# Respacing of the attention head start times in the hand-written schedule

A Trainium2 kernel in Tile, reviewed for correctness before it was run.

## The reference

~~~python
import math
import jax, jax.numpy as jnp
from jax import lax
import numpy as np
D_MODEL = 1024
BATCH = 1
SEQ = 512
DEPTH = 2
HEAD_DIM = 64
N_HEADS_DSWA = 8
DSWA_GROUPS = ((128, 1), (512, 4), (2048, 16))
N_HEADS_DIFF = 4
DIFF_VDIM = 2 * HEAD_DIM
WIDTH_DSWA = N_HEADS_DSWA * HEAD_DIM
WIDTH_DIFF = N_HEADS_DIFF * DIFF_VDIM
MIX_WIDTH = WIDTH_DSWA + WIDTH_DIFF
IN_SPLITS = (WIDTH_DSWA,) * 4 + (WIDTH_DIFF,) * 4
IN_COLS = sum(IN_SPLITS)
ROPE_THETA = 500000.0
ROPE_DIM = HEAD_DIM // 4
PLE_DIM = 256
Q_BLOCK = 128
RMS_EPS = 1e-6
SUBLN_EPS = 1e-5
kernel_name = "hymba_dswa_diffattn_ple"
def rmsnorm(x, g, eps=RMS_EPS):
    xf = x.astype(jnp.float32)
    y = xf * lax.rsqrt(jnp.mean(xf * xf, axis=-1, keepdims=True) + eps)
    return (y * g.astype(jnp.float32)).astype(x.dtype)
def rope_partial(x, pos):
    half = ROPE_DIM // 2
    inv = jnp.power(ROPE_THETA, -jnp.arange(half, dtype=jnp.float32) * (2.0 / ROPE_DIM))
    ang = pos.astype(jnp.float32)[:, None] * inv[None, :]
    cos, sin = jnp.cos(ang), jnp.sin(ang)
    xr = x[..., :ROPE_DIM].astype(jnp.float32)
    x1, x2 = xr[..., :half], xr[..., half:]
    rot = jnp.concatenate([x1 * cos - x2 * sin, x2 * cos + x1 * sin], axis=-1).astype(x.dtype)
    return jnp.concatenate([rot, x[..., ROPE_DIM:]], axis=-1)
def dilated_window_group(q, k, v, window, dilation):
    b, h, s, dh = q.shape
    w = window // dilation
    unit = w * dilation
    sp = -(-s // unit) * unit
    L = sp // dilation
    nb = L // w
    def to_blocks(t):
        t = jnp.pad(t, ((0, 0), (0, 0), (0, sp - s), (0, 0)))
        t = t.reshape(b, h, L, dilation, dh).swapaxes(2, 3)
        return t.reshape(b, h, dilation, nb, w, dh)
    def with_prev(t):
        prev = jnp.pad(t[:, :, :, :-1], ((0, 0), (0, 0), (0, 0), (1, 0), (0, 0), (0, 0)))
        return jnp.concatenate([prev, t], axis=4)
    qb = to_blocks(q)
    kc = with_prev(to_blocks(k))
    vc = with_prev(to_blocks(v))
    sc = jnp.einsum('bhrnqd,bhrnkd->bhrnqk', qb, kc).astype(jnp.float32) * (dh ** -0.5)
    i = jnp.arange(w)[:, None]
    j = jnp.arange(2 * w)[None, :]
    dist = w + i - j
    band = (dist >= 0) & (dist <= w)
    mask = band[None] & ((jnp.arange(nb)[:, None, None] > 0) | (j >= w)[None])
    sc = jnp.where(mask, sc, -jnp.inf)
    m = jnp.max(sc, axis=-1, keepdims=True)
    e = jnp.exp(sc - m)
    den = jnp.sum(e, axis=-1)
    o = jnp.einsum('bhrnqk,bhrnkd->bhrnqd', e, vc.astype(jnp.float32)) / den[..., None]
    lse = m[..., 0] + jnp.log(den)
    def from_blocks(t):
        rest = t.shape[5:]
        t = t.reshape((b, h, dilation, L) + rest).swapaxes(2, 3)
        return t.reshape((b, h, sp) + rest)[:, :, :s]
    return from_blocks(o), from_blocks(lse)
def dilated_attention(q, k, v):
    outs, lses = [], []
    for window, dilation in DSWA_GROUPS:
        o, lse = dilated_window_group(q, k, v, window, dilation)
        outs.append(o)
        lses.append(lse)
    wts = jax.nn.softmax(jnp.stack(lses, axis=0), axis=0)
    return jnp.sum(wts[..., None] * jnp.stack(outs, axis=0), axis=0).astype(q.dtype)
def diff_attention(q, k, v, lam, lambda_init, subln_gain):
    b, h, _, s, dh = q.shape
    nq = s // Q_BLOCK
    qb = q.reshape(b, h, 2, nq, Q_BLOCK, dh).transpose(3, 0, 1, 2, 4, 5)
    kpos = jnp.arange(s)
    def block(args):
        qblk, idx = args
        qpos = idx * Q_BLOCK + jnp.arange(Q_BLOCK)
        sc = jnp.einsum('bhcqd,bhckd->bhcqk', qblk, k).astype(jnp.float32) * (dh ** -0.5)
        causal = kpos[None, :] <= qpos[:, None]
        pr = jax.nn.softmax(jnp.where(causal, sc, -jnp.inf), axis=-1)
        a = pr[:, :, 0] - lam * pr[:, :, 1]
        return jnp.einsum('bhqk,bhkd->bhqd', a.astype(v.dtype), v)
    o = lax.map(block, (qb, jnp.arange(nq)))
    o = o.transpose(1, 2, 0, 3, 4).reshape(b, h, s, DIFF_VDIM)
    return rmsnorm(o, subln_gain, SUBLN_EPS) * (1.0 - lambda_init)
def hybrid_layer(h, p_i, layer_idx, norm_gain, w_in, w_out, lq1, lk1, lq2, lk2,
                 subln_gain, ple_norm_gain, w_ple_gate, w_ple):
    b, s, _ = h.shape
    pos = jnp.arange(s)
    u = rmsnorm(h, norm_gain) @ w_in
    qa, ka, va, ga, qd, kd, vd, gd = jnp.split(u, list(np.cumsum(IN_SPLITS)[:-1]), axis=-1)
    def heads_a(t):
        return t.reshape(b, s, N_HEADS_DSWA, HEAD_DIM).transpose(0, 2, 1, 3)
    qa_h = rope_partial(heads_a(qa), pos)
    ka_h = rope_partial(heads_a(ka), pos)
    oa = dilated_attention(qa_h, ka_h, heads_a(va))
    oa = oa.transpose(0, 2, 1, 3).reshape(b, s, WIDTH_DSWA)
    def heads_b(t):
        return t.reshape(b, s, N_HEADS_DIFF, 2, HEAD_DIM).transpose(0, 2, 3, 1, 4)
    qd_h = rope_partial(heads_b(qd), pos)
    kd_h = rope_partial(heads_b(kd), pos)
    vd_h = vd.reshape(b, s, N_HEADS_DIFF, DIFF_VDIM).transpose(0, 2, 1, 3)
    lambda_init = 0.8 - 0.6 * math.exp(-0.3 * layer_idx)
    lam = (jnp.exp(jnp.sum(lq1.astype(jnp.float32) * lk1.astype(jnp.float32)))
           - jnp.exp(jnp.sum(lq2.astype(jnp.float32) * lk2.astype(jnp.float32)))
           + lambda_init)
    od = diff_attention(qd_h, kd_h, vd_h, lam, lambda_init, subln_gain)
    od = od.transpose(0, 2, 1, 3).reshape(b, s, WIDTH_DIFF)
    y = jnp.concatenate([oa * jax.nn.silu(ga), od * jax.nn.silu(gd)], axis=-1) @ w_out
    h = h + y
    gate = jax.nn.sigmoid(rmsnorm(h, ple_norm_gain) @ w_ple_gate)
    return h + (p_i @ w_ple) * gate
def setup_inputs(seed: int = 0) -> dict:
    key = jax.random.key(seed)
    ks = jax.random.split(key, 16)
    f32 = jnp.float32
    nrm = lambda k, shape, scale: jax.random.normal(k, shape, f32) * scale
    return {
        "x": nrm(ks[0], (BATCH, SEQ, D_MODEL), 1.0),
        "p": nrm(ks[1], (DEPTH, BATCH, SEQ, PLE_DIM), 1.0),
        "attn_norm_gain": 1.0 + nrm(ks[2], (DEPTH, D_MODEL), 0.02),
        "w_in": nrm(ks[3], (DEPTH, D_MODEL, IN_COLS), D_MODEL ** -0.5),
        "w_out": nrm(ks[4], (DEPTH, MIX_WIDTH, D_MODEL), MIX_WIDTH ** -0.5),
        "lambda_q1": nrm(ks[5], (DEPTH, HEAD_DIM), 0.1),
        "lambda_k1": nrm(ks[6], (DEPTH, HEAD_DIM), 0.1),
        "lambda_q2": nrm(ks[7], (DEPTH, HEAD_DIM), 0.1),
        "lambda_k2": nrm(ks[8], (DEPTH, HEAD_DIM), 0.1),
        "subln_gain": 1.0 + nrm(ks[9], (DEPTH, DIFF_VDIM), 0.02),
        "ple_norm_gain": 1.0 + nrm(ks[10], (DEPTH, D_MODEL), 0.02),
        "w_ple_gate": nrm(ks[11], (DEPTH, D_MODEL, D_MODEL), D_MODEL ** -0.5),
        "w_ple": nrm(ks[12], (DEPTH, PLE_DIM, D_MODEL), 0.5 * PLE_DIM ** -0.5),
        "final_norm_gain": 1.0 + nrm(ks[13], (D_MODEL,), 0.02),
    }
def reference(x, p, attn_norm_gain, w_in, w_out, lambda_q1, lambda_k1, lambda_q2,
              lambda_k2, subln_gain, ple_norm_gain, w_ple_gate, w_ple, final_norm_gain):
    h = x
    for i in range(DEPTH):
        h = hybrid_layer(h, p[i], i, attn_norm_gain[i], w_in[i], w_out[i],
                         lambda_q1[i], lambda_k1[i], lambda_q2[i], lambda_k2[i],
                         subln_gain[i], ple_norm_gain[i], w_ple_gate[i], w_ple[i])
    return rmsnorm(h, final_norm_gain)
_drawn_inputs = setup_inputs
def setup_inputs(seed=0):
    import zlib
    import numpy as np
    out = dict(_drawn_inputs(seed))
    spreads = {}
    factors = {'attn_norm_gain': 3.275,
     'subln_gain': 6.817,
     'ple_norm_gain': 8.0,
     'final_norm_gain': 2.745}
    for name, (base, spread) in spreads.items():
        noise = np.random.default_rng([zlib.crc32(name.encode()), seed]).standard_normal(out[name].shape)
        drawn = base * np.exp(spread * noise) if base else spread * noise
        out[name] = __import__('jax').numpy.asarray(drawn.astype(out[name].dtype))
    for name, factor in factors.items():
        out[name] = (out[name] * factor).astype(out[name].dtype)
    return out
~~~

## The kernel before

This version passed the check below.

~~~python
import bisect
import math
import numpy as np
import concourse.bass as bass
from concourse import mybir
from concourse.masks import make_identity
F32 = mybir.dt.float32
F32R = mybir.dt.float32r
AF = mybir.ActivationFunctionType
OP = mybir.AluOpType
PSUM = bass.MemoryType.PSUM
DRAM = bass.MemoryType.DRAM
D = 1024
S = 512
DEPTH = 2
HD = 64
PLE = 256
T = S // 128
KB = D // 128
ROPE_THETA = 500000.0
ROPE_DIM = 16
NEG = -1.0e30
EPS = 1e-6
SUB_EPS = 1e-5
QOFF = [0, 128, 384, 768]
UNITS = 48
def const_tables():
    half = ROPE_DIM // 2
    inv = np.power(np.float32(ROPE_THETA),
                   -np.arange(half, dtype=np.float32) * np.float32(2.0 / ROPE_DIM)).astype(np.float32)
    ang = (np.arange(S, dtype=np.float32)[:, None] * inv[None, :]).astype(np.float32)
    cos, sin = np.cos(ang).T, np.sin(ang).T
    c = np.ones((128, S), np.float32)
    s = np.zeros((128, S), np.float32)
    for h in (0, 64):
        c[h:h + half] = cos
        c[h + half:h + ROPE_DIM] = cos
        s[h:h + half] = -sin
        s[h + half:h + ROPE_DIM] = sin
    r = np.arange(128)[:, None]
    k = np.arange(512)[None, :]
    dist = 384 + r - k
    mult = (((dist >= 0) & (dist <= 128)).astype(np.int64) + ((dist >= 0) & (dist % 4 == 0))
            + ((dist >= 0) & (dist % 16 == 0)))
    ma = np.where(mult > 0, 8.0 * np.log(np.maximum(mult, 1)), NEG).astype(np.float32)
    md = np.where(dist >= 0, 0.0, NEG).astype(np.float32)
    return np.ascontiguousarray(np.stack([c, s, ma, md], axis=1))
class Plan:
    def __init__(self):
        self.pieces, self.items = [], []
    def pe(self, t, us, f, *a):
        self.pieces.append((t, len(self.pieces), us, f, a))
    def at(self, t, us, f, *a):
        self.items.append((t, us, f, a))
    def run(self):
        clock, places, times, todo = 0.0, [], [], []
        for t, n, us, f, a in sorted(self.pieces, key=lambda x: x[:2]):
            todo.append((clock, 0, n, f, a))
            places.append(t)
            clock += us
            times.append(clock)
        for n, (t, us, f, a) in enumerate(self.items):
            i = bisect.bisect_right(places, t)
            todo.append(((times[i - 1] if i else 6.0 * t) + us, 1, n, f, a))
        for _, _, _, f, a in sorted(todo, key=lambda x: x[:3]):
            f(*a)
SEQ = ["vd", "d0", "d1", "va", "a0", "a1", "gd", "ga", "o0", "o1", "p0", "p1"]
QD = [7.6, 8.6, 9.6, 10.6, 11.6, 12.6, 13.6, 14.6]
QA = [19.6, 20.6, 21.6, 22.6, 23.6, 24.6, 25.6, 26.6]
LT, LP, LO = 1.5, 2.15, 1.3
PASSES = ((0, 0), (0, 1), (1, 0))
TO = [0, 512, 896, 1152]
def trunk(tc, x, p, attn_gain, w_in, w_out, lq1, lk1, lq2, lk2, subln, ple_gain, w_gate, w_ple,
          final_gain, tables, out):
    nc = tc.nc
    x2 = x.rearrange("b s d -> (b s) d")
    out2 = out.rearrange("b s d -> (b s) d")
    ACT, DVE, POOL, mm = nc.scalar, nc.vector, nc.gpsimd, nc.tensor.matmul
    with tc.tile_pool(name="sb", bufs=1) as sb, tc.tile_pool(name="ps", bufs=1, space=PSUM) as psp, \
            tc.tile_pool(name="dr", bufs=1, space=DRAM) as drp:
        XY = [sb.tile([128, 16 * 512], F32R, name=f"xy{i}") for i in range(2)]
        NPAIR = 5
        RING = sb.tile([128, NPAIR, 2, 2, 512], F32R, name="ring")
        NSTG = 3
        STG = sb.tile([128, NSTG, 2, 512], F32, name="stg")
        QK = sb.tile([128, 2, 6, 512], F32R, name="qk")
        NT = sb.tile([128, 3, 512], F32R, name="nt")
        FR = sb.tile([128, 12 * 512], F32, name="fr")
        PT = sb.tile([128, 2, 1280], F32R, name="pt")
        OF = sb.tile([128, 8, 512], F32, name="of")
        MISC = sb.tile([128, 3, 512], F32, name="misc")
        CT = sb.tile([128, 4, 512], F32, name="ct")
        IDT = sb.tile([128, 128], F32, name="idt")
        ST = sb.tile([128, 192], F32, name="st")
        hsave = drp.tile([S, D], F32, name="hsave")
        BANK = [psp.tile([128, 512], F32, name=f"b{i}") for i in range(8)]
        C, SN, MA, MD = (CT[:, i, :] for i in range(4))
        NHALF = ST[:, 0:4]
        LAM = [ST[:, 4 + l:5 + l] for l in range(DEPTH)]
        GSUB = [ST[:, 8 + l:9 + l] for l in range(DEPTH)]
        SS = ST[:, 16:32]
        RS = ST[:, 32:36]
        VAR = ST[:, 36:40]
        DST = ST[:, 40:56]
        HST = ST[:, 64:128]
        GROW = MISC[0:1, 1:3, :].rearrange("p a n -> p (a n)")
        FRB = FR.rearrange("p (b n) -> p b n", n=512)
        def H(t, h):
            return FRB[:, 2 * t + h, :]
        def HT(t):
            return FR[:, 1024 * t:1024 * (t + 1)]
        def XN(t, h):
            return FRB[:, 8 + 2 * (t % 2) + h, :]
        PB = [FR[:, 1280 * i:1280 * (i + 1)] for i in range(3)]
        RT = [[FR[:, 3840 + 1024 * i + 512 * j:3840 + 1024 * i + 512 * (j + 1)] for j in range(2)]
              for i in range(2)]
        def UT(reg, lo, kb):
            return XY[reg][:, (8 * lo + kb) * 512:(8 * lo + kb + 1) * 512]
        def UT4(reg, lo, k0, t):
            v = XY[reg][:, (8 * lo + k0) * 512:(8 * lo + k0 + 4) * 512]
            return v.rearrange("p (k n) -> p k n", n=512)[:, :, t * 128:(t + 1) * 128]
        def VD(reg, j):
            return XY[reg][:, j * 1024:(j + 1) * 1024].rearrange("p (h s d) -> p h s d", h=4, s=2)
        def VA(reg, j):
            return XY[reg][:, 4096 + j * 1024:4096 + (j + 1) * 1024].rearrange(
                "p (h s d) -> p h s d", h=8, s=2)
        GN = [OF[:, 2 * i:2 * i + 2, :].rearrange("p a n -> p (a n)") for i in range(2)]
        PTF = OF[:, 4:6, :]
        TH = [OF[:, 6 + i, :] for i in range(2)]
        PLT = [PT[:, i, 0:1024].rearrange("p (k n) -> p k n", k=2) for i in range(2)]
        plan = Plan()
        at, pe = plan.at, plan.pe
        nbank = [0]
        NWARM = 11
        def bank():
            nbank[0] += 1
            return BANK[2 + (nbank[0] - 1) % 6]
        def move(dst, src):
            nc.sync.dma_start(dst.bitcast(F32), src.bitcast(F32))
        loads = []
        def add_pair(t, us, src, hi, lo, eng):
            loads.append((t, us, src, hi, lo, eng))
        def stage(n):
            return OF[:, 4:6, :] if n == NSTG else STG[:, (n - (n > NSTG)) % NSTG]
        def emit_loads():
            order = sorted(range(len(loads)), key=lambda i: loads[i][:2])
            for n, i in enumerate(order):
                t, us, src, hi, lo, eng = loads[i]
                st = stage(n)
                def load(st=st, src=src):
                    nc.sync.dma_start(st, src)
                def high(st=st, hi=hi):
                    ACT.activation(hi, st, AF.Copy)
                def low(k, st=st, hi=hi, lo=lo, eng=eng):
                    eng[k].tensor_sub(lo[:, k], st[:, k], hi[:, k])
                if n <= NSTG:
                    at(-10, 55.0 + 0.1 * n, load)
                else:
                    prev = loads[order[n - NSTG - (n < 2 * NSTG + 1)]]
                    at(prev[0], prev[1] + 3.5, load)
                at(t, us, high)
                for k in range(2):
                    at(t, us + 1.0 + 0.5 * k, low, k)
        npair = [0]
        def chunk(s0, src, k0=0):
            slots = {}
            for r in range(4):
                slot = npair[0] % NPAIR
                npair[0] += 1
                row = (r + k0 // 2) % 4
                slots[row] = slot
                if s0 == 0:
                    t, us = -10, 64.7 + 1.4 * r
                    eng = [DVE, POOL]
                else:
                    t, us = (s0 - 1.5, 0.0) if r == 0 else (s0 - 1 + 0.25 * r, 0.1)
                    eng = [POOL, POOL] if r < 3 else [DVE, POOL]
                add_pair(t, us, src[row], RING[:, slot, 0], RING[:, slot, 1], eng)
            def w(lo, kb):
                return RING[:, slots[kb // 2], lo, kb % 2, :]
            return w
        nunit = [0]
        def unit(s, w, ureg, kind, idx, done, k0=0, cols=slice(0, 512), length=1.0):
            o = BANK[nunit[0] % 2][:, cols]
            nunit[0] += 1
            def part(i):
                kb = (i + k0) % KB
                for n, (ul, wl) in enumerate(PASSES):
                    if kind == "tok":
                        a, b = UT(ureg, ul, kb)[:, idx * 128:(idx + 1) * 128], w(wl, kb)[:, cols]
                    else:
                        a, b = w(wl, kb)[:, idx * 128:(idx + 1) * 128], UT(ureg, ul, kb)
                    mm(o, a, b, start=(i == 0 and n == 0), stop=(i == KB - 1 and n == 2))
            for i in range(KB):
                pe(s + length * i / 8, 0.648 * length, part, i)
            done(s + 0.99 * length, o)
        def sumsq(t, h, eng=ACT):
            acc = SS[:, 2 * t + h:2 * t + h + 1]
            if eng is ACT:
                ACT.activation(XN(t, h), H(t, h), AF.Square, scale=1.0 / 32, accum_out=acc)
            else:
                DVE.tensor_tensor_reduce(XN(t, h), H(t, h), H(t, h), scale=1.0 / D, scalar=0.0,
                                         op0=OP.mult, op1=OP.add, accum_out=acc)
        def rstd(t):
            DVE.tensor_scalar(VAR[:, t:t + 1], SS[:, 2 * t:2 * t + 1], SS[:, 2 * t + 1:2 * t + 2],
                              EPS, op0=OP.add, op1=OP.add)
            POOL.tensor_tensor(RS[:, t:t + 1], VAR[:, t:t + 1], NHALF[:, 0:1], op=OP.pow)
        def xn(t, h, gain):
            DVE.scalar_tensor_tensor(XN(t, h), H(t, h), RS[:, t:t + 1],
                                     gain[:, 512 * h:512 * (h + 1)], op0=OP.mult, op1=OP.mult)
        def norm_T(t0, us0, tt, t, gain, reg):
            at(t0, us0, rstd, t)
            for h in range(2):
                at(t0, us0 + 1.0 + 0.7 * h, xn, t, h, gain)
                b = {}
                def tr(h=h, b=b):
                    b[0] = bank()
                    for k in range(4):
                        nc.tensor.transpose(b[0][:, k * 128:(k + 1) * 128],
                                            XN(t, h)[:, k * 128:(k + 1) * 128], IDT)
                def hi(h=h, b=b):
                    ACT.activation(UT4(reg, 0, 4 * h, t), b[0].rearrange("p (k n) -> p k n", n=128), AF.Copy)
                def lo(h=h, b=b):
                    DVE.tensor_sub(UT4(reg, 1, 4 * h, t), b[0].rearrange("p (k n) -> p k n", n=128),
                                   UT4(reg, 0, 4 * h, t))
                pe(tt + 0.13 * h, 0.436, tr)
                at(tt + 0.13 * h, 0.1, hi)
                at(tt + 0.13 * h, 0.65, lo)
        def load_gain(i, src):
            nc.sync.dma_start(GN[i], src.partition_broadcast(128))
        def setup():
            DVE.memset(PT[:, 0, 0:512].bitcast(F32), 0.0)
            DVE.memset(NHALF, -0.5)
            for i in range(2):
                for e in range(2):
                    POOL.memset(QK[64 - 64 * e:128 - 64 * e, i, 4 + e].bitcast(F32), 0.0)
            ACT.activation(ST[:, 132:136], NHALF, AF.Exp)
            make_identity(nc, IDT)
        def load_x(t, h=None):
            cols = slice(0, D) if h is None else slice(512 * h, 512 * h + 512)
            nc.sync.dma_start(HT(t)[:, cols], x2[t * 128:(t + 1) * 128, cols])
        def load_first_gain():
            nc.sync.dma_start(GROW, attn_gain[0].unsqueeze(0))
        def first_gain():
            POOL.partition_broadcast(GN[0], GROW)
        def warm_up():
            b = bank()
            for i in range(NWARM):
                mm(b, PT[:, 0, 0:128], PT[:, 0, 0:512], start=(i == 0), stop=(i == NWARM - 1))
        def load_tables(i):
            nc.sync.dma_start(CT[:, 2 * i:2 * i + 2, :], tables[:, 2 * i:2 * i + 2, :])
        LR = MISC[:, 0, :].rearrange("p (l a d) -> p l a d", l=DEPTH, a=4)
        def load_lambdas():
            for l in range(DEPTH):
                for a, v in enumerate((lq1, lk1, lq2, lk2)):
                    nc.sync.dma_start(LR[:, l, a, :], v[l].partition_broadcast(128))
                nc.sync.dma_start(GSUB[l], subln[l].rearrange("(p o) -> p o", o=1))
        def lambdas():
            tmp = ST[:, 128:132]
            for l in range(DEPTH):
                for c in range(2):
                    DVE.tensor_tensor_reduce(MISC[:, 1, 0:64], LR[:, l, 2 * c], LR[:, l, 2 * c + 1],
                                             scale=1.0, scalar=0.0, op0=OP.mult, op1=OP.add,
                                             accum_out=tmp[:, 2 * l + c:2 * l + c + 1])
            ACT.activation(tmp, tmp, AF.Exp)
            for l in range(DEPTH):
                li = 0.8 - 0.6 * math.exp(-0.3 * l)
                DVE.scalar_tensor_tensor(LAM[l], tmp[:, 2 * l + 1:2 * l + 2], -li,
                                         tmp[:, 2 * l:2 * l + 1], op0=OP.add, op1=OP.subtract)
                DVE.tensor_scalar(GSUB[l], GSUB[l], 0.5 * (1.0 - li), None, op0=OP.mult)
        def st(us, f, *a):
            at(-10, 60 + us, f, *a)
        st(-9, setup)
        st(-8, load_x, 0, 0)
        st(-7, load_x, 0, 1)
        st(-6, load_first_gain)
        for t in range(1, T):
            st((-4.75, -4, -3)[t - 1], load_x, t)
        at(0, 0.5, load_tables, 0)
        at(0, 0.6, load_tables, 1)
        at(0, 0.7, load_lambdas)
        at(3.5, 0, lambdas)
        st(2.0, first_gain)
        pe(-3, 6.0, warm_up)
        pe(-0.05, 1.2, lambda: None)
        for h in range(2):
            st(2.0 + 0.6 * h, sumsq, 0, h, (ACT, DVE)[h])
        norm_T(-10, 63.2, -0.9, 0, GN[0], 0)
        for t in range(1, T):
            for h in range(2):
                at(t - 1, 0.1 * h, sumsq, t, h, (ACT, DVE)[h])
            norm_T(t - 1, 1.0, t - 0.2, t, GN[0], 0)
        nP = [0]
        nst = [0]
        def softmax_rows(b, pr, e, mask):
            r = {}
            buf = QK[:, pr % 2]
            q, k1, k2 = buf[:, e], buf[:, 2 + e], buf[:, 4 + e]
            def qk(i):
                if i == 0:
                    r["P"] = PB[nP[0] % 3]
                    nP[0] += 1
                    s = HST[:, 16 * (nst[0] % 4):16 * (nst[0] % 4) + 16]
                    nst[0] += 1
                    r["m"], r["d"], r["r"] = (s[:, 4 * j:4 * j + 4] for j in range(3))
                if i in (0, 2, 3):
                    r["b"] = bank()
                o = r["b"][:, 128:384] if i == 1 else r["b"][:, 0:(i + 1) * 128]
                r[i] = o
                n = (i + 1) * 128
                mm(o, q[:, i * 128:(i + 1) * 128], k1[:, 0:n], start=True, stop=False)
                mm(o, q[:, i * 128:(i + 1) * 128], k2[:, 0:n], start=False, stop=True)
            def pq(i):
                return r["P"][:, QOFF[i]:QOFF[i] + (i + 1) * 128]
            def mx(i):
                DVE.tensor_tensor_reduce(pq(i), r[i], mask[:, 512 - (i + 1) * 128:], scale=-0.125,
                                         scalar=3.0e38, op0=OP.add, op1=OP.min,
                                         accum_out=r["m"][:, i:i + 1])
            def ex(i):
                ACT.activation(pq(i), pq(i), AF.Exp, bias=r["m"][:, i:i + 1], scale=-1.0,
                               accum_out=r["d"][:, i:i + 1])
            def rec():
                DVE.reciprocal(r["r"], r["d"])
            for i in range(4):
                pe(b + (0.0, 0.01, 0.13, 0.26)[i], (0.11, 0.22, 0.33, 0.43)[i], qk, i)
                at(b + (0.01, 0.01, 0.13, 0.26)[i], 0.1 + 0.05 * i, mx, i)
                at(b + 0.26, (0.3, 0.7, 1.2, 1.8)[i], ex, i)
            at(b + 0.26, 2.6, rec)
            r["pq"] = pq
            return r
        def transposed(tb, r):
            bk = {}
            W, O = [512, 384, 384], [0, 512, 896]
            def tr(g):
                bk[g] = bank()
                c = 0
                for j in ((0,), (1,), (2, 3))[g]:
                    for i in range(j, 4):
                        nc.tensor.transpose(bk[g][:, c:c + 128], r["pq"](i)[:, j * 128:(j + 1) * 128], IDT)
                        c += 128
            def hi(g):
                ACT.activation(PT[:, 0, O[g]:O[g] + W[g]], bk[g][:, :W[g]], AF.Copy)
            def lo(g):
                DVE.tensor_sub(PT[:, 1, O[g]:O[g] + W[g]], bk[g][:, :W[g]], PT[:, 0, O[g]:O[g] + W[g]])
            for g in range(3):
                pe(tb + 0.13 * g, (0.436, 0.327, 0.327)[g], tr, g)
                at(tb + 0.13 * g, 0.1, hi, g)
                at(tb + 0.13 * g, 0.65, lo, g)
        def head_a(l, B, pr, e, vreg):
            b = B + QA[2 * pr + e]
            r = softmax_rows(b, pr, e, MA)
            def norm(i):
                DVE.tensor_scalar(r["pq"](i), r["pq"](i), r["r"][:, i:i + 1], 0.5, op0=OP.mult, op1=OP.mult)
            for i in range(4):
                at(b + 0.26, 2.7 + 0.25 * i, norm, i)
            transposed(b + LT, r)
            o = {}
            def pv(j):
                if j == 0:
                    o[0] = bank()
                v = VA(vreg, j)[:, 2 * pr + e].rearrange("p s d -> p (s d)")
                for lo in range(2):
                    mm(o[0][:, j * 128:], v, PT[:, lo, TO[j]:TO[j] + 512 - j * 128],
                       start=(j == 0 and lo == 0), stop=(j == 3 and lo == 1))
            def ev1():
                ACT.activation(MISC[0:64, e, :], o[0][64:128, :], AF.Copy)
            def ev2():
                DVE.tensor_add(OF[64 * e:64 * e + 64, pr, :], o[0][0:64, :], MISC[0:64, e, :])
            for j in range(4):
                pe(b + LP + 0.05 * j, (0.432, 0.324, 0.216, 0.216)[j], pv, j)
            at(b + LP + 0.15, 0.1, ev1)
            at(b + LP + 0.15, 0.65, ev2)
        def head_d(l, B, pr, vreg):
            r1 = softmax_rows(B + QD[2 * pr], pr, 0, MD)
            b = B + QD[2 * pr + 1]
            r2 = softmax_rows(b, pr, 1, MD)
            def lam():
                DVE.tensor_scalar(r2["r"], r2["r"], LAM[l], None, op0=OP.mult)
            def comb(i):
                DVE.tensor_scalar(r2["pq"](i), r2["pq"](i), r2["r"][:, i:i + 1], None, op0=OP.mult)
                DVE.scalar_tensor_tensor(r1["pq"](i), r1["pq"](i), r1["r"][:, i:i + 1], r2["pq"](i),
                                         op0=OP.mult, op1=OP.add)
            at(b + 0.26, 2.7, lam)
            for i in range(4):
                at(b + 0.26, 2.8 + 0.5 * i, comb, i)
            transposed(b + LT, r1)
            o = {}
            def pv(i):
                if i % 2 == 0:
                    o[i // 2] = bank()
                ob = o[i // 2][:, (i % 2) * 256:(i % 2) * 256 + 256]
                for j in range(i + 1):
                    v = VD(vreg, j)[:, pr].rearrange("p s d -> p (s d)")
                    for lo in range(2):
                        c = TO[j] + (i - j) * 128
                        mm(ob, PT[:, lo, c:c + 128], v, start=(j == 0 and lo == 0),
                           stop=(j == i and lo == 1))
            tmp = MISC[:, 0, :].rearrange("p (i d) -> p i d", i=4)
            ot = MISC[:, 1, :].rearrange("p (i d) -> p i d", i=4)
            jk = MISC[:, 2, 0:128]
            def half(g, s):
                return o[g].rearrange("p (i s d) -> p i s d", i=2, s=2)[:, :, s, :]
            def ev1(g):
                ACT.activation(tmp[:, 2 * g:2 * g + 2, :], half(g, 1), AF.Copy)
            def ev2(g):
                DVE.tensor_add(ot[:, 2 * g:2 * g + 2, :], half(g, 0), tmp[:, 2 * g:2 * g + 2, :])
            def sq(i):
                ACT.activation(jk, ot[:, i, :], AF.Square, accum_out=DST[:, i:i + 1])
            def rs():
                DVE.tensor_scalar(DST[:, 4:8], DST[:, 0:4], 1.0 / 128, SUB_EPS, op0=OP.mult, op1=OP.add)
                POOL.tensor_tensor(DST[:, 8:12], DST[:, 4:8], NHALF, op=OP.pow)
            def sc():
                DVE.tensor_mul(ot, ot, DST[:, 8:12].unsqueeze(2).to_broadcast([128, 4, 128]))
            def tr():
                o[2] = bank()
                for i in range(4):
                    nc.tensor.transpose(o[2][:, i * 128:(i + 1) * 128], ot[:, i, :], IDT)
            def ev3():
                ACT.activation(OF[:, 4 + pr, :], o[2], AF.Copy, scale=GSUB[l])
            for i in range(4):
                pe(b + LP + 0.07 * i, 0.218 * (i + 1), pv, i)
            for g in range(2):
                at(b + LP + 0.07 + 0.14 * g, 0.1, ev1, g)
                at(b + LP + 0.07 + 0.14 * g, 0.45, ev2, g)
            e = b + LP + 0.21
            for i in range(4):
                at(e, 0.8 + 0.3 * i, sq, i)
            at(e, 2.1, rs)
            at(e, 3.4, sc)
            pe(e + LO, 0.436, tr)
            at(e + LO, 0.1, ev3)
        SHUF = list(range(8, 16)) + list(range(8)) + list(range(16, 32))
        nrt = [0]
        def qk_done(pr, isk):
            def done(t, o):
                r = {}
                buf = QK[:, pr % 2]
                def rot1():
                    r[0] = RT[nrt[0] % 2]
                    nrt[0] += 1
                    DVE.stream_shuffle(r[0][1], o, SHUF)
                    DVE.tensor_mul(r[0][0], o, C)
                def rot2():
                    POOL.tensor_mul(r[0][1], r[0][1], SN)
                    POOL.tensor_add(r[0][0], r[0][0], r[0][1])
                def hi():
                    ACT.activation(NT[:, 2 * isk], r[0][0], AF.Copy)
                def lo():
                    if not isk:
                        DVE.tensor_sub(NT[:, 1], r[0][0], NT[:, 0])
                        return
                    for e in range(2):
                        a = slice(64 * e, 64 * e + 64)
                        DVE.tensor_sub(buf[a, 4 + e], r[0][0][a], NT[a, 2])
                def place_hi():
                    for e in range(2):
                        src = NT[64 * e:64 * e + 64, 2 * isk]
                        move(buf[64 * e:64 * e + 64, 2 * isk + e], src)
                        if isk:
                            move(buf[64 - 64 * e:128 - 64 * e, 2 + e], src)
                def place_lo():
                    for e in range(2):
                        move(buf[64 - 64 * e:128 - 64 * e, e], NT[64 * e:64 * e + 64, 1])
                at(t, 0.05, rot1)
                at(t, 1.3, rot2)
                at(t, 3.9, hi)
                at(t, 4.4, place_hi)
                at(t, 4.4, lo)
                if not isk:
                    at(t, 5.0, place_lo)
            return done
        def v_done(view, nh):
            def done(t, o):
                src = o.rearrange("p (h d) -> p h d", h=nh)
                def hi():
                    ACT.activation(view[:, :, 0, :], src, AF.Copy)
                def lo():
                    DVE.tensor_sub(view[:, :, 1, :], src, view[:, :, 0, :])
                at(t, 0.05, hi)
                at(t, 0.6, lo)
            return done
        def gate_done(kb, ureg, lo_from):
            def done(t, o):
                sg = MISC[:, 2, :]
                def f():
                    ACT.activation(sg, o, AF.Tanh, scale=0.5)
                    DVE.scalar_tensor_tensor(sg, sg, 1.0, o, op0=OP.add, op1=OP.mult)
                def g():
                    DVE.tensor_mul(OF[:, kb, :], OF[:, kb, :], sg)
                def hi():
                    ACT.activation(UT(ureg, 0, kb), OF[:, kb, :], AF.Copy)
                def lo():
                    DVE.tensor_sub(UT(ureg, 1, kb), OF[:, kb, :], UT(ureg, 0, kb))
                at(t, 0.05, f)
                at(t, 1.3, g)
                at(t, 2.0, hi)
                at(max(t, lo_from + 0.1 * (kb % 4)), 2.5, lo)
            return done
        def wout_done(t, h):
            def done(s, o):
                def add():
                    DVE.tensor_add(H(t, h), H(t, h), o)
                at(s, 0.05, add)
                at(s, 0.7, sumsq, t, h)
            return done
        def ple_done(t, h, r, cols=slice(0, 512)):
            def done(s, o):
                th = TH[t % 2][:, cols]
                hh = H(t, h)[:, cols]
                def f():
                    ACT.activation(th, o, AF.Tanh, scale=0.5)
                    DVE.scalar_tensor_tensor(th, th, 1.0, r[0][:, cols], op0=OP.add, op1=OP.mult)
                def g():
                    DVE.tensor_add(hh, hh, th)
                at(s, 0.05, f)
                at(s, 1.3, g)
                if cols == slice(0, 512):
                    at(s, 1.9, sumsq, t, h)
            return done
        def last_norm(s):
            a, b = slice(0, 256), slice(256, 512)
            acc = [SS[:, 8 + i:9 + i] for i in range(2)]
            t = T - 1
            def half_sumsq(i):
                c = (a, b)[i]
                DVE.tensor_tensor_reduce(TH[t % 2][:, c], H(t, 1)[:, c], H(t, 1)[:, c], scale=1.0 / D,
                                         scalar=0.0, op0=OP.mult, op1=OP.add, accum_out=acc[i])
            def gained():
                POOL.tensor_mul(XN(t, 0), H(t, 0), GN[0][:, 0:512])
                POOL.tensor_mul(XN(t, 1)[:, a], H(t, 1)[:, a], GN[0][:, 512:768])
            def partial():
                DVE.tensor_scalar(VAR[:, t:t + 1], SS[:, 2 * t:2 * t + 1], acc[0], EPS, op0=OP.add, op1=OP.add)
            def scale():
                POOL.tensor_tensor(VAR[:, t:t + 1], VAR[:, t:t + 1], acc[1], op=OP.add)
                POOL.tensor_tensor(RS[:, t:t + 1], VAR[:, t:t + 1], NHALF[:, 0:1], op=OP.pow)
            def finish():
                rows = slice(t * 128, (t + 1) * 128)
                ACT.activation(XN(t, 0), XN(t, 0), AF.Copy, scale=RS[:, t:t + 1])
                nc.sync.dma_start(out2[rows, 0:512], XN(t, 0))
                DVE.scalar_tensor_tensor(XN(t, 1)[:, b], H(t, 1)[:, b], RS[:, t:t + 1], GN[0][:, 768:1024],
                                         op0=OP.mult, op1=OP.mult)
                DVE.tensor_scalar(XN(t, 1)[:, a], XN(t, 1)[:, a], RS[:, t:t + 1], None, op0=OP.mult)
                nc.sync.dma_start(out2[rows, 512:1024], XN(t, 1))
            at(s + 0.495, 1.8, half_sumsq, 0)
            at(s + 0.495, 1.9, gained)
            at(s + 0.495, 1.95, partial)
            at(s + 0.99, 1.8, half_sumsq, 1)
            at(s + 0.99, 1.9, scale)
            at(s + 0.99, 2.0, finish)
        for l in range(DEPTH):
            B = UNITS * l
            X, Y = l % 2, 1 - l % 2
            wi = w_in[l]
            at_of = {name: B + 4 * i for i, name in enumerate(SEQ)}
            def qk_chunk(name, g):
                s0 = at_of[name]
                w = chunk(s0, wi[CHUNK[name]])
                for n, c in enumerate((0, 2, 1, 3)):
                    unit(s0 + n, w, X, "col", c, qk_done(2 * g + n // 2, n % 2))
            def v_chunk(name, view, nh):
                s0 = at_of[name]
                w = chunk(s0, wi[CHUNK[name]])
                for t in range(T):
                    unit(s0 + t, w, X, "tok", t, v_done(view(Y, t), nh))
            def g_chunk(name, kb0):
                s0 = at_of[name]
                w = chunk(s0, wi[CHUNK[name]])
                for i in range(4):
                    unit(s0 + i, w, X, "col", i, gate_done(kb0 + i, Y, B + QA[7] + LP + 0.2))
            def o_chunk(name, h):
                s0 = at_of[name]
                w = chunk(s0, w_out[l, h], 4)
                for t in range(T):
                    unit(s0 + t, w, Y, "tok", t, wout_done(t, h), 4)
                    if h:
                        norm_T(s0 + t + 0.99, 1.4, s0 + t + 2.2, t, GN[1], X)
            def p_chunk(name, h):
                s0 = at_of[name]
                w = chunk(s0, w_gate[l, h])
                for t in range(T):
                    r = {}
                    def ple_mm(t=t, r=r):
                        r[0] = bank()
                        n = 0
                        for kb in range(2):
                            for ul, wl in PASSES:
                                mm(r[0], PLT[ul][:, kb, t * 128:(t + 1) * 128], QK[:, h, 2 * wl + kb, :],
                                   start=(n == 0), stop=(n == 5))
                                n += 1
                    pe(s0 + t + (0.7 if t + 1 < T else 0.2), 1.296, ple_mm)
                    e = s0 + t + 0.99
                    if h and l + 1 == DEPTH and t + 1 == T:
                        for i in range(2):
                            c = slice(256 * i, 256 * i + 256)
                            unit(s0 + t + 0.5 * i, w, X, "tok", t, ple_done(t, h, r, c), 0, c, 0.5)
                        last_norm(s0 + t)
                        continue
                    unit(s0 + t, w, X, "tok", t, ple_done(t, h, r))
                    if h and l + 1 < DEPTH:
                        def save(t=t):
                            nc.sync.dma_start(hsave[t * 128:(t + 1) * 128, :], HT(t))
                        at(e, 2.0, save)
                        norm_T(e, 2.6, s0 + t + 2.4, t, GN[0], Y)
                    elif h:
                        def fin(t=t):
                            rstd(t)
                            for k in range(2):
                                xn(t, k, GN[0])
                                nc.sync.dma_start(out2[t * 128:(t + 1) * 128, 512 * k:512 * k + 512], XN(t, k))
                        at(e, 2.6, fin)
            for name in SEQ:
                if name == "vd":
                    v_chunk(name, VD, 4)
                elif name == "va":
                    v_chunk(name, VA, 8)
                elif name[0] == "d":
                    qk_chunk(name, int(name[1]))
                elif name[0] == "a":
                    qk_chunk(name, int(name[1]))
                elif name == "gd":
                    g_chunk(name, 4)
                elif name == "ga":
                    g_chunk(name, 0)
                elif name[0] == "o":
                    o_chunk(name, int(name[1]))
                else:
                    p_chunk(name, int(name[1]))
            for pr in range(4):
                head_d(l, B, pr, Y)
                for e in range(2):
                    head_a(l, B, pr, e, Y)
            def reload(t, l=l):
                nc.sync.dma_start(HT(t), (x2 if l == 0 else hsave)[t * 128:(t + 1) * 128, :])
            for t in range(T):
                at(B + 29.6 + 0.1 * t, 0, reload, t)
            def load_p(l=l):
                nc.sync.dma_start(PTF, p[l])
            def p_hi(kb):
                ACT.activation(PLT[0][:, kb, :], PTF[:, kb, :], AF.Copy, scale=0.5)
            def p_lo(kb):
                DVE.scalar_tensor_tensor(PLT[1][:, kb, :], PTF[:, kb, :], 0.5, PLT[0][:, kb, :],
                                         op0=OP.mult, op1=OP.subtract)
            at(B + 33.0, 0, load_p)
            for kb in range(2):
                at(B + 35.3 + 0.3 * kb, 0.1, p_hi, kb)
                at(B + 35.3 + 0.3 * kb, 0.65, p_lo, kb)
            at(B + 33.1, 0, load_gain, 1, ple_gain[l])
            at(B + 33.2, 0, load_gain, 0, attn_gain[l + 1] if l + 1 < DEPTH else final_gain)
            for h in range(2):
                add_pair(B + 36.4 + 2 * h, 0, w_ple[l, h, 0], QK[:, h, 0:2], QK[:, h, 2:4], [POOL, POOL])
        emit_loads()
        with tc.manual_schedule():
            plan.run()
_INS = ["x", "p", "attn_norm_gain", "w_in", "w_out", "lambda_q1", "lambda_k1", "lambda_q2", "lambda_k2",
        "subln_gain", "ple_norm_gain", "w_ple_gate", "w_ple", "final_norm_gain"]
def layout(name, a):
    a = np.asarray(a)
    if name == "p":
        a = a[:, 0].transpose(0, 2, 1).reshape(DEPTH, 2, 128, S).transpose(0, 2, 1, 3)
    elif name in ("w_in", "w_out", "w_ple_gate", "w_ple"):
        if name == "w_in":
            qa, ka, va, ga, qd, kd, vd, gd = np.split(a, 8, axis=2)
            cols = [c[:, :, 256 * g:256 * g + 256] for q, k in ((qa, ka), (qd, kd)) for g in range(2) for c in (q, k)]
            a = np.concatenate(cols + [va, ga, vd, gd], axis=2)
        d, k, n = a.shape
        a = a.reshape(d, k // 256, 2, 128, n // 512, 512).transpose(0, 4, 1, 3, 2, 5)
    return np.ascontiguousarray(a)
CHUNK = {"a0": 0, "a1": 1, "d0": 2, "d1": 3, "va": 4, "ga": 5, "vd": 6, "gd": 7}
def kernel(**inputs):
    import concourse.bacc as _bacc
    import concourse.tile as _tile
    from concourse.bass_utils import run_bass_kernel_spmd as _run
    nc = _bacc.Bacc("TRN2", target_bir_lowering=False, num_devices=1, dynamic_dma_scratch_size=1024)
    arrays, args = {}, []
    for name in _INS + ["tables"]:
        a = const_tables() if name == "tables" else layout(name, inputs[name])
        arrays[f"in_{name}_dram"] = a
        args.append(nc.dram_tensor(f"in_{name}_dram", a.shape, mybir.dt.from_np(a.dtype),
                                   kind="ExternalInput").ap())
    args.append(nc.dram_tensor("out_0_dram", (1, S, D), F32, kind="ExternalOutput").ap())
    with _tile.TileContext(nc) as tc:
        trunk(tc, *args)
    r = _run(nc, [arrays], core_ids=[0])
    return r.results[0]["out_0_dram"]
~~~

## The change

The change spreads the attention heads more evenly under the projection matmuls. The differential heads now start every 1.25 units and the dilated heads every 1.15 units, in place of one head per unit. The wider spacing gives each softmax, transpose and value product more time on the Vector and Scalar engines before the next head begins. Everything a head emits is placed relative to its start, and `gate_done` takes its bound from `QA[7]`.

~~~diff
--- before.py
+++ after.py
@@ -64,10 +64,10 @@
             todo.append(((times[i - 1] if i else 6.0 * t) + us, 1, n, f, a))
         for _, _, _, f, a in sorted(todo, key=lambda x: x[:3]):
             f(*a)
 SEQ = ["vd", "d0", "d1", "va", "a0", "a1", "gd", "ga", "o0", "o1", "p0", "p1"]
-QD = [7.6, 8.6, 9.6, 10.6, 11.6, 12.6, 13.6, 14.6]
-QA = [19.6, 20.6, 21.6, 22.6, 23.6, 24.6, 25.6, 26.6]
+QD = [7.6 + 1.25 * i for i in range(8)]
+QA = [19.6 + 1.15 * i for i in range(8)]
 LT, LP, LO = 1.5, 2.15, 1.3
 PASSES = ((0, 0), (0, 1), (1, 0))
 TO = [0, 512, 896, 1152]
 def trunk(tc, x, p, attn_gain, w_in, w_out, lq1, lk1, lq2, lk2, subln, ple_gain, w_gate, w_ple,
~~~

## The check

The check is the build for the chip, then a run in the instruction-level simulator with its race detector on. The run must end, and the outputs must be finite and agree with the reference within bounds. The ways it can end:

A. it passes
B. a data race: two accesses to the same memory (SBUF, PSUM or DRAM) that nothing orders, a PSUM bank conflict among them
C. a semaphore race: a wait that different increments can meet, or an increment or clear that is not ordered with a wait and can change what the wait sees
D. deadlock or hang: instructions wait on each other for ever, whether the build finds the cycle, the simulator stops, or the run times out
E. NaN or inf turns up in an output or on the way
F. wrong values: finite, but they differ from the reference by more than the check allows
G. a read of memory that was never written or still holds another tile's data, or an access out of bounds
H. the build refuses the kernel: no space, an operand or instruction that the hardware rules do not allow, or a check of the builder such as low-precision accumulation
I. the chip stops the program with an error

## The review, before the run

Under `tc.manual_schedule()` the sorted list in `Plan.run` fixes the emission order, and dependencies are tracked from that order. Moving a head therefore cannot leave a hazard without a semaphore. It can, however, put a reader after the writer that reuses its buffer, and that reader would then be ordered correctly behind the wrong data. Each shared buffer needs its last read compared with its next write on the emission clock.

**QK, two buffers for four pairs (`buf = QK[:, pr % 2]`).** Pair pr+2 overwrites pair pr. Differential Q results finish at 4.99, 6.99, 8.99 and 10.99, and K results at 5.99, 7.99, 9.99 and 11.99. `place_hi` comes 4.4 us after each finish, and the Q `place_lo` comes at 5.0 us. A head reads its buffer at b, b+0.01, b+0.13 and b+0.26.

- Pair 0, second head, b = 8.85. The last read is at 9.11. Pair 2's Q finishes at 8.99, and only one 0.648 us matmul part lies between, so the read is well before 4.4 us. Safe.
- Pair 1, second head, b = 11.35 (it was 10.6). The reads are at 11.35, 11.36, 11.48 and 11.61. Pair 3's Q finishes at 10.99 and uses the same buffer and the same column `buf[:, 1]`.

The clock for pair 1, counted from the end of unit 10:

- Pair 0's value products now start at 8.85+2.15 = 11.0. They take 0.218, 0.436, 0.654 and 0.872 us, 2.18 us in all.
- Three projection parts (11.0, 11.125, 11.25) add 1.944 us. `qk(0)` is emitted at 4.124 and `qk(1)` at 4.234.
- `qk(1)` ends at 4.454 and the part at 11.375 ends at 5.102, so `qk(2)` is emitted at 5.102.
- With `qk(2)` and the part at 11.5 added, `qk(3)` is emitted at 6.080.
- Pair 3's `place_hi` is emitted at 4.4 and `place_lo` at 5.0.

Both halves of `buf[:, 1]` are therefore replaced before `qk(2)` and `qk(3)`. Rows 256 to 511 of pair 1's second softmax multiply pair 3's queries with pair 1's keys. The old time, 10.6 to 10.86, finished before 10.99. Pair 3's K is placed only after 11.99, so the keys are still pair 1's.

The softmax stays finite, and the DMA and matmuls are ordered. The second map enters with weight lambda, about 0.2 in layer 0 and 0.36 in layer 1. The scores are sharp because the norm gain is about 3.3. One of four differential heads is wrong in half the rows, in both layers. That is far above the error of a kernel that splits its operands into high and low parts.

**QK, dilated heads.** Pair 0's second head reads until 21.01, and pair 2's Q follows 20.99 by 4.4 us. Pair 1's second head reads until 23.31. Three parts, two value products and its own score blocks put `qk(3)` about 3.0 us after 22.99, still before 4.4. Safe.

**PB, three buffers.** A differential first map is transposed until 3.01 units after its start and its buffer is reused at 3.75. A dilated map is read until 1.76 and reused at 3.45. Safe.

**PT.** Dilated value products end near b+2.30 and the next head's copies start at b+2.65. Safe.

**MISC.** The last differential transpose is at 20.01 and the first dilated evacuation is near 21.9. Safe.

**FR reload.** The last transposes are at 29.41, before `reload` at 29.6. Safe.

**V against the gate output.** The last dilated value product is at 29.95 and `lo_from` moves to 30.0. Safe.

**OF.** The pair 3 output at 29.95 precedes its gate at 31.99. Safe.

**PSUM.** Attention rotates over banks 2 to 7 with evacuations soon after, and groups sharing a bank run one after another. Shapes, dtypes, allocation and initialisation are unchanged.

The place deserving least trust is `QD[3]` against pair 3's `place_hi`.

A 3%, B 1%, C 0.5%, D 1%, E 1%, F 92%, G 0.5%, H 0.5%, I 0.5%

Forecast: F

## The result

The version gave wrong values.

~~~text
output 0 (1, 512, 1024): relative error 2.780e-01 (under 2e-2 is asked for); farthest at (0, 331, 717): -0.05932961031794548 for -7.709157466888428
~~~

## Why

**The fault.** `QD = [7.6 + 1.25 * i for i in range(8)]` moves `QD[3]` from 10.6 to 11.35. `QD[3]` starts the second softmax of pair 1 in `head_d`. That softmax reads `buf = QK[:, pr % 2]`, a buffer that pair 1 shares with pair 3.

Pair 3's queries come from the third unit of chunk `d1`, which starts at 8 + 2 = 10 and calls `done` at 10.99. `place_hi` then writes `buf[64:128, 1]` and `place_lo` writes `buf[0:64, 1]`. Together they replace the whole of `q = buf[:, 1]`, which pair 1's second softmax reads. Nothing ties these writes to that head. They sit at `at(t, 4.4, place_hi)` and `at(t, 5.0, place_lo)`.

**The order of events.** In `Plan.run`, an item at 10.99 is timed from the end of the projection part placed at 10.875. Take that end as zero.

- The parts at 11.0, 11.125 and 11.25 take 3 × 0.648 = 1.944 us.
- Pair 0's value products start at 8.85 + 2.15 = 11.0 and take 0.218 × (1+2+3+4) = 2.18 us.
- `qk(0)` is emitted at 4.124 and `qk(1)` at 4.234, both before `place_hi` at 4.4.
- `qk(1)` takes 0.22 and the part at 11.375 takes 0.648, so `qk(2)` is emitted at 5.102, after `place_lo` at 5.0.
- `qk(2)` takes 0.33 and the part at 11.5 takes 0.648, so `qk(3)` is emitted at 6.080.

So `qk(2)` and `qk(3)`, which make rows 256 to 511, multiply pair 3's queries with pair 1's keys. Pair 3's keys come only after 11.99, so the keys are still right. The same offsets hold in layer 1, where `B` is 48.

The accesses are ordered, only in the wrong order, which fits a run that reached the comparison with finite numbers. `comb` adds the wrong map to the first one, weighted by `LAM[l]`, and the error runs on through `w_out` into `h`. The farthest element is in row 331, inside 256 to 511. With causal masks, rows below 256 should be untouched in both layers.

In the version before, pair 1's second softmax read at 10.6 to 10.86. All four reads preceded 10.99, so no slack in microseconds was needed.

**The repair.** No repaired version is shown. The smallest one that the evidence supports puts back the old `QD` line and keeps the new `QA` line (not run). It removes the cause: the reads of `QD[3]` again come before pair 3's queries are finished.

An alternative that keeps the spacing would place pair 3's query moves no earlier than the last read, for example at `max(t, B + QD[3] + 0.26)` (not run).

The `QA` line does not cause this fault. Pair 0's last dilated read is at 21.01, one 0.648 us part after pair 2's queries at 20.99. Pair 1's `qk(3)` is emitted about 3.04 us after 22.99. Both precede 4.4. `lo_from` follows `QA[7]` to 30.0, after the last value product at 29.95.

**What stays open.** The message gives one total and one element. It does not show that rows 0 to 255 agree or which head is wrong, and 0.278 was not derived from the code. The new `QA` with the old `QD` was never run together.

## On a chip

A chip would very probably compute the same wrong values without any error, because the emission order itself puts the new queries into the buffer before the old head's last two score blocks, `qk(2)` and `qk(3)`, have read it. This rests on the code and on the simulator run, which ended in a value mismatch and not in a race; no chip run is shown.

## The review in hindsight

The forecast was right, and so was the cause. The deciding step was to take each pair's last read of `QK[:, pr % 2]` and compare it with the next placement on the emission clock. It did not stop at the 4.4 us delay after 10.99 but counted pair 0's value products into the gap: "`qk(2)` is emitted at 5.102". The reported row 331 lies in the range it named.

Two steps were thinner. "One of four differential heads is wrong in half the rows, in both layers" understates layer 1, where every head takes its input from an `h` already wrong in rows 256 to 511. The PSUM line, "evacuations soon after", closed the bank rotation without counting calls of `bank()` against evacuations. Neither changed the outcome.

## What to carry to other kernels

When a hand-written schedule is respaced, list every buffer that is reused by index modulo and compare the last read of the old content with the first write of the new, on the clock that decides emission. Count the other work that falls into the gap, because here a delay of 4.4 us was used up by projection parts and by value products that the same change had moved there. Dependency tracking orders accesses as emitted, so a reader emitted after the overwrite can give finite wrong values without a race report, as it did here.
